# A change to a kernel

A Trainium2 kernel in raw Bass. Each change is traced through the code before it is run; then its result is given, and at the end why.

## The inputs

From the reference program:

~~~python
D_MODEL = 1024
BATCH = 1
SEQ = 256
DEPTH = 2
D_MIX = D_MODEL
N_MIXERS = 4
GROUP_W = D_MIX // N_MIXERS
MLA_HEADS = 4
MLA_V = GROUP_W // MLA_HEADS
MLA_NOPE = MLA_V
MLA_ROPE = MLA_NOPE // 2
MLA_Q_RANK = D_MODEL // 4
MLA_KV_RANK = D_MODEL // 8
ROPE_THETA = 10000.0
MAX_START = 4096
CONV_CH = GROUP_W
CONV_K = 3
GMLP_GROUPS = 4
GMLP_CHUNK = 128
NSA_HEADS = 4
NSA_DH = GROUP_W // NSA_HEADS
CMP_LEN = 32
CMP_STRIDE = 16
CMP_HIDDEN = 4 * NSA_DH
SEL_LEN = 64
N_SELECT = 16
WINDOW = 512
Q_BLOCK = 128
FORCE_SCORE = 1e4
D_FF = 7 * D_MODEL // 2
N_EXPERTS = 8
TOP_K = 2
EPS = 1e-6
NEG = -1e30
IN_SIZES = (MLA_Q_RANK, MLA_KV_RANK, MLA_ROPE,
            CONV_CH, CONV_CH, CONV_CH,
            GROUP_W, GROUP_W,
            NSA_HEADS * NSA_DH,
            NSA_DH, NSA_DH, NSA_DH, NSA_DH, NSA_DH, NSA_DH,
            NSA_HEADS * 3)
D_IN = sum(IN_SIZES)
kernel_name = 'hybrid_mla_conv_gmlp_nsa_moe'
~~~

The reference program's inputs, by name, type and shape:

~~~text
x: float32 [1, 256, 1024]
positions: int32 [1, 256]
attn_norm: float32 [2, 1024]
w_in: float32 [2, 1024, 2348]
mla_q_norm: float32 [2, 256]
mla_w_uq: float32 [2, 256, 384]
mla_kv_norm: float32 [2, 128]
mla_w_ukv: float32 [2, 128, 512]
conv_w: float32 [2, 3, 256]
gmlp_ln: float32 [2, 256]
gmlp_w_s: float32 [2, 4, 128, 128]
gmlp_b_s: float32 [2, 4, 128]
nsa_pe_k: float32 [2, 32, 64]
nsa_w1_k: float32 [2, 2048, 256]
nsa_w2_k: float32 [2, 256, 64]
nsa_pe_v: float32 [2, 32, 64]
nsa_w1_v: float32 [2, 2048, 256]
nsa_w2_v: float32 [2, 256, 64]
group_norm: float32 [2, 4, 256]
w_o: float32 [2, 1024, 1024]
ffn_norm: float32 [2, 1024]
dense_w_gate: float32 [1, 1024, 3584]
dense_w_up: float32 [1, 1024, 3584]
dense_w_down: float32 [1, 3584, 1024]
moe_router: float32 [1, 1024, 8]
moe_w_gate: float32 [1, 8, 1024, 3584]
moe_w_up: float32 [1, 8, 1024, 3584]
moe_w_down: float32 [1, 8, 3584, 1024]
final_norm: float32 [1024]
~~~

## The kernel

This version passes the check below. Parts that the changes do not touch are left out, as marked.

~~~python
from contextlib import ExitStack
import concourse.bass as bass
from concourse import mybir
ALU = mybir.AluOpType
ACT = mybir.ActivationFunctionType
F32 = mybir.dt.float32
F32R = mybir.dt.float32r
I32 = mybir.dt.int32
AX_X = mybir.AxisListType.X
P = 128
EPS = 1e-6
NEG = -1e30
# ... lines 13 to 22 left out
W = 512
RING = 3
PARTS = 3
def hybrid_trunk(nc, x, positions, rope_inv, attn_norm, w_in, mla_q_norm, mla_w_uq, mla_kv_norm, mla_w_ukv,
# ... lines 27 to 29 left out
    _, SEQ, D = x.shape
    L = attn_norm.shape[0]
    NB = SEQ // P
    KT = D // P
    D_IN = w_in.shape[2]
    FF = dense_w_gate.shape[2]
    FS = FF // W
    E = moe_w_gate.shape[1]
# ... lines 38 to 43 left out
    at = [sum(sizes[:i]) for i in range(len(sizes) + 1)]
# ... lines 45 to 50 left out
    ORDER = [(0, 0, 0), (0, 0, 1), (1, 0, 0), (1, 0, 1)]
# ... lines 52 to 54 left out
    PIECES = len(ORDER)
# ... lines 56 to 58 left out
    WIDE = 2 * W
    MOE_CHUNKS = [(c, min(WIDE, FF - c)) for c in range(0, FF, WIDE)]
    MC = len(MOE_CHUNKS)
    M = E * MC
    MOE_ORDER = []
    for m in range(M + 1):
# ... lines 65 to 67 left out
        if m:
            MOE_ORDER += [(2, m - 1, i) for i in range(MOE_CHUNKS[(m - 1) % MC][1] // (W // 2))]
    assert len(MOE_ORDER) == E * PIECES
# ... lines 71 to 78 stand in the diff
        row_at[name] = rows
        rows += n
    assert rows <= P
    with ExitStack() as ctx:
        def sb(name, shape, dt=F32):
            return ctx.enter_context(nc.sbuf_tensor(name, shape, dt))
        def sem(name):
            return ctx.enter_context(nc.semaphore(name))
        bank = [ctx.enter_context(nc.psum_tensor(f"bank{i}", [P, W], F32)) for i in range(8)]
# ... lines 88 to 91 left out
        xs = sb("xs", [P, NB, D])
# ... lines 93 to 105 left out
        iota_s = sb("iota_s", [P, P])
# ... lines 107 to 146 left out
        w8 = sb("w8", [P, E])
# ... lines 148 to 152 left out
        gd = sb("gd", [P, 3, NB])
        rsg = sb("rsg", [P, 3, NB, E])
# ... lines 155 to 160 stand in the diff
        eqm = sb("eqm", [P, E])
        pick = sb("pick", [P, 3 * NB, E])
        col = sb("col", [P, 3 * NB])
        gm = sb("gm", [P, NB, P])
        gg = sb("gg", [P, NB, P])
        ggT = sb("ggT", [P, NB, P])
        keep = sb("keep", [P, NB, E])
        kval = sb("kval", [P, NB, E])
        ksel = sb("ksel", [P, 2, NB, E])
        kgate = sb("kgate", [P, 2, NB])
# ... lines 171 to 177 stand in the diff
        proj = tsb("proj", [P, NB, D_IN])
        gel = tsb("gel", [P, NB, 2 * GW])
# ... lines 180 to 186 left out
        in_h = projecting.enter_context(nc.sbuf_tensor("in_h", [P, 2, KT * W // 2], F32R))
        in_l = projecting.enter_context(nc.sbuf_tensor("in_l", [P, 2, KT * W // 2], F32R))
# ... lines 189 to 205 left out
        part_h = sb("part_h", [P, PARTS, KT * W // 2], F32R)
        part_l = sb("part_l", [P, PARTS, KT * W // 2], F32R)
        xh = sb("xh", [P, KT, SEQ], F32R)
        xl = sb("xl", [P, KT, SEQ], F32R)
# ... lines 210 to 215 stand in the diff
        landed = [sem(f"piece_landed{i}") for i in range(2 * RING)]
        s_hi = sem("high_part_ready")
        s_lo = sem("low_part_ready")
        s_used = sem("piece_used")
# ... lines 220 to 331 left out
        m_sg = sem("moe_silu_ready")
        m_hid = sem("moe_hidden_ready")
        m_hT = sem("moe_hidden_turned")
        m_hTh = sem("moe_hidden_turned_high")
        m_hTl = sem("moe_hidden_turned_low")
        m_gm = sem("moe_slot_matrices_ready")
        m_xep = sem("moe_rows_in_psum")
        m_xe = sem("moe_rows_high")
        m_xl = sem("moe_rows_low")
        m_ggp = sem("moe_gates_turned")
        m_ggT = sem("moe_gates_ready")
        m_ye = sem("moe_out_ready")
        m_ysp = sem("moe_scattered")
        m_add = sem("moe_added")
        m_park = sem("moe_out_parked")
# ... lines 347 to 352 stand in the diff
        def ring_ready(eng, q):
            eng.wait_ge(loaded[q % RING], 16 * (q // RING + 1))
# ... lines 355 to 358 left out
        def piece_ready(eng, f, j):
            eng.wait_ge(landed[j % (2 * RING)], f * (16 * PIECES // (2 * RING)) + 16 * (j // (2 * RING) + 1))
        def past(eng, signal, value):
            if not (isinstance(value, int) and value <= 0):
                eng.wait_ge(signal, value)
        wtile = [ring[:, s, :] for s in range(RING)]
        piece_in = [ring[:, j // 2, (j % 2) * (KT * W // 2):(j % 2 + 1) * (KT * W // 2)] for j in range(2 * RING)]
        def split_schedule(split, silu, product, turned_out):
            for j in range(PIECES + 1):
                if j - PARTS >= 0:
                    part, n, hh = ORDER[j - PARTS]
                    if (part, hh) == (0, 0) and n:
                        turned_out(n - 1)
                    if silu and (part, hh) == (0, 1):
                        silu(n)
                    if product and (part, hh) == (1, 1):
                        product(n)
                if j < PIECES:
                    split(j)
            turned_out(FS - 1)
        AHEAD = ((0, 1), (2,))
        def unless_ahead(f, split):
            def split_rest(j):
                if not (isinstance(f, int) and j in AHEAD[0]):
                    split(j)
            return split_rest
        LAST = M - 1
        def halves(m):
            return MOE_CHUNKS[m % MC][1] // W
        def turn_at(m, half):
# ... lines 389 to 400 stand in the diff
        EARLY = PARTS
# ... lines 402 to 437 left out
        def _(sp):
# ... lines 439 to 455 left out
            def load_mixer(l):
                q = chunk_mix[l]
                for j, (c, n) in enumerate(IN_CHUNKS):
# ... lines 459 to 464 left out
                    if q == 0:
                        sp.dma_start(half_chunk(0, 0, n), src[:, 0:KT // 2, :]).then_inc(s_first, 16)
                        sp.dma_start(half_chunk(0, 1, n), src[:, KT // 2:, :]).then_inc(loaded[0], 16)
# ... lines 468 to 473 left out
                    q += 1
# ... lines 475 to 486 stand in the diff
                    else:
                        src = wd[n * W + hh * W // 2:n * W + (hh + 1) * W // 2, :]
                        k = 2
# ... lines 490 to 512 stand in the diff
            for dst, src in row_loads[1::2]:
                sp.dma_start(dst, src).then_inc(s_rows, 16)
# ... lines 515 to 518 left out
            sp.wait_ge(s_over, 1)
            n_over = sp.value_load(over_i[0:1, 0:1], min_val=0, max_val=MAX_OVER)
# ... lines 521 to 527 stand in the diff
            sp.wait_ge(s_out, 16 * NB)
        @block.gpsimd
        def _(pool):
            pc_n = [0]
            def link(ins):
                pc_n[0] += 1
                ins.then_inc(s_pchain, 1)
                pool.wait_ge(s_pchain, pc_n[0])
# ... lines 536 to 556 left out
            for b in range(NB):
                link(pool.affine_select(out=cmask[:, b, :], in_=cmask[:, b, :], compare_op=ALU.is_ge, fill=NEG,
                                        base=b * P - (CMP_LEN - 1), pattern=[[-CMP_STRIDE, 16]],
                                        channel_multiplier=1))
# ... lines 561 to 566 stand in the diff
                pool.tensor_tensor(dst, src, neghalf[:, 0:n], ALU.pow).then_inc(signal, 1)
            for l in range(L):
# ... lines 569 to 583 left out
                for b in range(NB):
                    pool.wait_ge(s_hms, NB * l + b + 1)
# ... lines 586 to 593 stand in the diff
                past(pool, m_comb, n - NB + 1)
                pool.indirect_dma_start(out=fetched[:, b, :], out_offset=None, in_=parked,
                                        in_offset=bass.IndirectOffsetOnAxis(ap=krow[:, k, b:b + 1], axis=0)
                                        ).then_inc(m_fetch[n], 16)
            pool.wait_ge(s_ms, L + 1)
            root(ms[:, 0:NB], rs[:, 0:NB], NB, s_rs)
        @block.tensor
        def _(pe):
            def mm(o, lhsT, rhs, start, stop):
                return nc.tensor.matmul(o, lhsT, rhs, start=start, stop=stop)
# ... lines 604 to 845 left out
            def output(l):
# ... lines 847 to 863 left out
                for b in range(NB):
                    for j in range(2):
                        for k in (KT - 2, KT - 1):
# ... lines 867 to 873 stand in the diff
                        for k in range(4):
                            last = turn(bank[2 + b if blocks == 2 else 1][:, k * P:(k + 1) * P], hid[:, b, k * P:(k + 1) * P])
# ... lines 876 to 882 stand in the diff
                            past(pe, s_sg, c * FS + n)
                        if (part, hh) == (1, 0):
# ... lines 885 to 955 left out
            def scatter(m):
                pe.wait_ge(s_ye, m + 1)
                for b in range(NB):
                    for half in range(2):
                        last = mm(bank[6 - 2 * b + half][:, :], ggT[:, b, :], ye[:, half * W:(half + 1) * W],
                                  True, True)
                last.then_inc(s_ysp, 1)
            def gather_expert(e, r):
                if e == 0 and r == 0:
# ... lines 965 to 972 stand in the diff
                        last = mm(bank[7 if e else 6 + r][:, k * P:(k + 1) * P], xs[:, b, kk_ * P:(kk_ + 1) * P],
# ... lines 974 to 980 stand in the diff
            def scatter_last(r):
                if r == 0:
                    pe.wait_ge(m_ye, E)
                    pe.wait_ge(m_ggT, 1)
                b, half = divmod(r, 2)
                mm(bank[4 + r][:, :], ggT[:, b, :], ye[:, half * W:(half + 1) * W], True, True).then_inc(m_ysp, 1)
# ... lines 987 to 1007 stand in the diff
                    for half in range(n // W):
                        for k in range(ks):
                            kk_, at_ = i * ks + k, k * n + half * W
                            last = product3(bank[2 * part + half][:, :], xh[:, kk_, cs], xl[:, kk_, cs],
# ... lines 1012 to 1018 stand in the diff
                        for k in range(2):
                            kk_, at_ = 2 * i + k, k * D + side * W
                            hs_ = slice((kk_ % 4) * P, (kk_ % 4 + 1) * P)
                            last = product3(bank[4 + side][:, :], hTh[:, kk_ // 4, hs_], hTl[:, kk_ // 4, hs_],
                                            wh[:, at_:at_ + W], wl[:, at_:at_ + W],
                                            m % MC == 0 and kk_ == 0, m % MC == MC - 1 and kk_ == n // P - 1)
                last.then_inc(s_used, 1)
# ... lines 1026 to 1039 left out
            with pe.Fori(0, MAX_OVER) as i:
                with pe.If(n_over > i):
                    pe.wait_ge(s_ysa, i + 1)
                    gather(i)
# ... lines 1044 to 1050 stand in the diff
            act.wait_ge(s_vz, 1)
            for dst, src in row_loads[0::2]:
                act.dma_start(dst, src).then_inc(s_rows, 16)
            def copy(dst, src, scale=1.0):
                return nc.scalar.activation(dst, src, ACT.Copy, scale=scale)
            sq = [0]
            def square(src, scale, total):
# ... lines 1058 to 1074 left out
            def split(f, j):
                piece_ready(act, f, j)
                past(act, s_used, f * PIECES + (j - PARTS + 1))
                copy(part_h[:, j % PARTS, :], piece_in[j % (2 * RING)]).then_inc(s_hi, 1)
# ... lines 1079 to 1252 left out
                    def ffn(f, blocks, c=0):
                        def silu(n):
                            act.wait_ge(s_used, f * PIECES + (AT[0, n, 1] + 1))
                            past(act, s_hid, c * FS + n)
                            if blocks == 2:
                                act.wait_ge(s_hrs, NB)
                            for b in range(blocks):
                                i = nc.scalar.activation(sg[:, b, :], bank[b][:, :], ACT.Silu,
                                                         scale=rs[:, b:b + 1] if blocks == 2 else 1.0)
                            i.then_inc(s_sg, 1)
                        def turned_out(n):
                            act.wait_ge(s_hT, c * FS + (n + 1))
                            for b in range(blocks):
                                i = copy(hTh[:, b, :], bank[2 + b if blocks == 2 else 1][:, :])
                            i.then_inc(s_hTh, 1)
                        split_schedule(unless_ahead(f, lambda j: split(f, j)), silu, None, turned_out)
# ... lines 1269 to 1273 left out
            def rows_from(m):
                act.wait_ge(s_used, m * PIECES + (E + 2) * PIECES)
                copy(ye[:, 0:W], bank[4][:, :])
                copy(ye[:, W:], bank[5][:, :]).then_inc(s_ye, 1)
# ... lines 1278 to 1283 left out
            def gates_out(n):
                act.wait_ge(s_ggp, n + 1)
# ... lines 1286 to 1295 stand in the diff
                             columns("ffn", KT * (L - 1) + kk_))
                i.then_inc(m_xe, 1)
# ... lines 1298 to 1312 stand in the diff
                act.wait_ge(m_ggp, 1)
                copy(ggT[:, :, :].rearrange("p b t -> p (b t)"), bank[7][:, 0:NB * P]).then_inc(m_ggT, 1)
            rows_high(0, 0)
            rows_high(0, 1)
            for j in range(E * PIECES + 1):
# ... lines 1318 to 1322 left out
                if p in GATHER_AT:
                    rows_high(*GATHER_AT[p])
                if p in GATES_AT and GATES_AT[p] == E - 1:
# ... lines 1326 to 1332 stand in the diff
            n_over = act.value_load(over_i[0:1, 0:1], min_val=0, max_val=MAX_OVER)
# ... lines 1334 to 1339 left out
            act.wait_ge(s_h, 2 * L)
            mean_squares()
        @block.vector
        def _(dve):
            ch = [0]
            def link(ins):
                ch[0] += 1
                ins.then_inc(s_chain, 1)
                dve.wait_ge(s_chain, ch[0])
            def tt(o, a, b, op):
                return nc.vector.tensor_tensor(o, a, b, op)
            def ts(o, a, s1, s2, op0, op1=None):
                if op1 is None:
                    return nc.vector.tensor_scalar(o, a, s1, None, op0)
                return nc.vector.tensor_scalar(o, a, s1, s2, op0, op1)
            dve.wait_ge(s_const, 1)
# ... lines 1356 to 1369 stand in the diff
                j, hh = divmod(p, 2)
                dve.wait_ge(s_inh, 2 * NIN * l + p + 1)
                n, k = IN_CHUNKS[j][1], 0 if p else 2
                tt(half_part(in_l, p, n)[:, k:, :], half_chunk(chunk_mix[l] + j, hh, n)[:, k:, :],
                   half_part(in_h, p, n)[:, k:, :].bitcast(F32), ALU.subtract).then_inc(s_inl, 1)
            def first_low(l):
                dve.wait_ge(s_fh, l + 1)
                tt(first[:, 1, :].rearrange("p (k n) -> p k n", k=2), half_chunk(chunk_mix[l], 0, W)[:, 0:2, :],
                   first[:, 0, :].rearrange("p (k n) -> p k n", k=2).bitcast(F32), ALU.subtract).then_inc(s_fl, 1)
# ... lines 1379 to 1394 left out
            for l in range(L):
# ... lines 1396 to 1591 left out
                else:
                    for k in range(KT):
                        if k % 2 == 0:
                            dve.wait_ge(s_xh, k // 2 + 1)
                        i = nc.vector.scalar_tensor_tensor(
                            out=xl[:, k, :], in0=bank[FFN_BANK[k // 2]][:, (k % 2) * SEQ:(k % 2 + 1) * SEQ],
# ... lines 1598 to 1604 stand in the diff
                            past(dve, s_hT, c * FS + n)
                            for b in range(blocks):
                                if blocks == 2:
                                    i = nc.vector.scalar_tensor_tensor(
                                        out=hid[:, b, :], in0=bank[2 + b][:, :], scalar=rs[:, b:b + 1],
                                        in1=sg[:, b, :], op0=ALU.mult, op1=ALU.mult)
                                else:
                                    i = tt(hid[:, b, :], bank[2 + b][:, :], sg[:, b, :], ALU.mult)
                            i.then_inc(s_hid, 1)
                        def turned_out(n):
                            dve.wait_ge(s_hTh, c * FS + (n + 1))
                            for b in range(blocks):
# ... lines 1617 to 1623 stand in the diff
                    for half in range(2):
                        for b in range(NB):
                            tt(h[:, b, half * W:(half + 1) * W], h[:, b, half * W:(half + 1) * W],
                               bank[4 + 2 * b + half][:, :], ALU.add).then_inc(s_hd, 1)
# ... lines 1628 to 1656 left out
            def slots(n, key, done):
                ts(eqm[:, :], key, cnt[:, 0:1], None, ALU.is_equal).then_inc(s_col, 1)
                dve.wait_ge(s_col, COLS * n + 1)
                tt(pick[:, :, :], rsg[:, :, :, :].rearrange("p k b e -> p (k b) e"),
                   eqm[:, None, :].to_broadcast([P, 3 * NB, E]), ALU.mult).then_inc(s_col, 1)
                ts(cnt[:, 0:1], cnt[:, 0:1], 1.0, None, ALU.add).then_inc(s_col, 1)
                dve.wait_ge(s_col, COLS * n + 3)
                nc.vector.tensor_reduce(col[:, :], pick[:, :, :], AX_X, ALU.add).then_inc(s_col, 1)
                dve.wait_ge(s_col, COLS * n + 4)
                for b in range(NB):
                    ts(gm[:, b, :], iota_s[:, :], col[:, b:b + 1], col[:, NB + b:NB + b + 1],
                       ALU.is_equal, ALU.mult)
                    i = ts(gg[:, b, :], iota_s[:, :], col[:, b:b + 1], col[:, 2 * NB + b:2 * NB + b + 1],
                           ALU.is_equal, ALU.mult)
                i.then_inc(done, 1)
# ... lines 1672 to 1680 left out
            def add(m):
                dve.wait_ge(s_ysp, m + 1)
                for b in range(NB):
                    for half in range(2):
                        i = tt(h[:, b, half * W:(half + 1) * W], h[:, b, half * W:(half + 1) * W],
                               bank[6 - 2 * b + half][:, :], ALU.add)
                i.then_inc(s_yadd, 1)
# ... lines 1688 to 1698 stand in the diff
                        out=xl[:, kk_, cs], in0=bank[7 if e else 6 + r][:, k * P:(k + 1) * P],
                        scalar=columns("ffn", KT * (L - 1) + kk_), in1=xh[:, kk_, cs].bitcast(F32),
                        op0=ALU.mult, op1=ALU.subtract)
                i.then_inc(m_xl, 1)
# ... lines 1703 to 1722 stand in the diff
                for k in range(2):
# ... lines 1724 to 1730 left out
            def add_fetched(n):
# ... lines 1732 to 1734 left out
                nc.vector.scalar_tensor_tensor(out=h[:, b, :], in0=fetched[:, b, :], scalar=kgate[:, k, b:b + 1],
                                               in1=h[:, b, :], op0=ALU.mult, op1=ALU.add).then_inc(m_comb, 1)
            def add_last(r):
                dve.wait_ge(m_ysp, r + 1)
                b, half = divmod(r, 2)
                tt(h[:, b, half * W:(half + 1) * W], h[:, b, half * W:(half + 1) * W],
                   bank[4 + r][:, :], ALU.add).then_inc(m_add, 1)
            experts = iota_s[:, 0:E]
            slots(0, experts, m_gm)
            for j in AHEAD[1]:
# ... lines 1745 to 1751 stand in the diff
            link(tt(okey[:, 0, :], okey[:, 0, :], okey[:, 1, :], ALU.mult))
# ... lines 1753 to 1755 left out
            link(nc.vector.tensor_reduce(over_f[:, 1:], over_e[:, :, :], AX_X, ALU.add))
# ... lines 1757 to 1767 stand in the diff
                if p in FETCH_ADD_AT:
# ... lines 1769 to 1777 stand in the diff
                add_last(r)
            dve.wait_ge(m_add, 4)
# ... lines 1780 to 1786 stand in the diff
            with dve.Fori(0, MAX_OVER) as i:
# ... lines 1788 to 1794 stand in the diff
            for b in range(NB):
# ... lines 1796 to 1818 left out
~~~

## The check

Each version is built for the chip and then run in the instruction-level simulator with its race detector on. The run must end, and the outputs must be finite and agree with the reference within bounds. A version can fail by a data race, a semaphore race, a deadlock, NaN or inf, wrong values, a read of memory that it has not written, or a refusal by the build. The simulator fills memory that was never written with NaN and refuses most reads of bytes that still belong to an earlier tile. The race detector takes semaphore waits and drains, with what follows from them, as order. Queue order serves between TensorE's matmuls and transposes, except in the row-tile case below; on another engine it does not order a compute instruction's write after an earlier compute instruction's read, whatever the distance. It also counts as data races, when nothing orders them, two engines on one PSUM bank and 32-partition quadrant, reads included; two matmuls from different row tiles of one tiling mode into one bank and quadrant; and two Pool instructions in which different Q7 cores both read or both write the same 16 partitions, the cores being counted from each operand's start partition. A wait on an engine's compute instruction covers its earlier compute instructions. Most reads of SBUF or PSUM bytes last written under another tensor's name are refused, padding included.

## Change 1, to the kernel above

~~~diff
--- before.py
+++ after.py
@@ -71,8 +71,25 @@
     MOE_AT = {piece: j for j, piece in enumerate(MOE_ORDER)}
     def last_piece(part, m):
         return MOE_AT[part, m, MOE_CHUNKS[m % MC][1] // (W // 2) - 1]
-    SLOTS = P
+    SLOTS, FEW = P, P // 2
+    NARROW = (False, True, False, True, False, True, False, False)
+    NARROWS = sum(NARROW)
+    RANK_AT = [a for a in range(E) if not NARROW[a]] + [a for a in range(E) if NARROW[a]]
     MAX_OVER = 2 * SEQ // (SLOTS + 1)
+    assert len(NARROW) == E and not NARROW[0] and not NARROW[E - 1] and RANK_AT[0] == 0
+    MOE_NARROW = [NARROW[m // MC] for _, m, _ in MOE_ORDER]
+    WIDE_J = [j for j in range(len(MOE_ORDER)) if not MOE_NARROW[j]]
+    WIDE_N = {j: n for n, j in enumerate(WIDE_J)}
+    assert len(WIDE_J) == (E - NARROWS) * PIECES
+    def turns_before(m, low=False):
+        return sum((1 if NARROW[i // MC] else MOE_CHUNKS[i % MC][1] // W) for i in range(m)
+                   if not (low and NARROW[i // MC]))
+    def rounds_before(a, low=False):
+        return sum((1 if NARROW[i] else 2) for i in range(a) if not (low and NARROW[i]))
+    def rows_before(a):
+        return sum((FEW if NARROW[i] else SLOTS) for i in range(a))
+    def parks_before(a):
+        return sum((2 if NARROW[i] else 1) for i in range(a))
     row_at, rows = {}, 0
     for name, n in (("attn", L * KT), ("ffn", L * KT), ("q", L * QR // P), ("kv", L * KVR // P),
                     ("group", L * KT), ("bs", L * 4), ("pe_k", L * 16), ("pe_v", L * 16)):
@@ -155,6 +172,18 @@
         cnt = sb("cnt", [P, 2])
         total = sb("total", [P, E])
         okey = sb("okey", [P, 2, E])
+        rank_key = sb("rank_key", [P, E])
+        rank_at = sb("rank_at", [P, E])
+        row_at_rank = sb("row_at_rank", [P, E])
+        rank_cmp = sb("rank_cmp", [P, E, E])
+        rank_hot = sb("rank_hot", [P, E, E])
+        row_base = sb("row_base", [P, E])
+        rank = sb("rank", [P, E])
+        place = sb("place", [P, E])
+        cap = sb("cap", [P, E])
+        stays = sb("stays", [P, E])
+        order_f = sb("order_f", [P, E])
+        order_i = sb("order_i", [P, E], I32)
         over_e = sb("over_e", [P, MAX_OVER, E])
         over_f = sb("over_f", [P, 1 + MAX_OVER])
         over_i = sb("over_i", [P, 1 + MAX_OVER], I32)
@@ -171,7 +200,7 @@
         krow_f = sb("krow_f", [P, 2, NB])
         krow = sb("krow", [P, 2, NB], mybir.dt.uint32)
         fetched = xT[:, :, :].rearrange("p k t -> p (k t)").rearrange("p (b n) -> p b n", b=NB)
-        parked = nc.dram_tensor("parked", [(E - 1) * P, D], F32).ap()
+        parked = nc.dram_tensor("parked", [rows_before(E - 1), D], F32).ap()
         temporary = ExitStack()
         def tsb(name, shape):
             return temporary.enter_context(nc.sbuf_tensor(name, shape, F32))
@@ -210,6 +239,8 @@
         hTh = sb("hTh", [P, NB, W], F32R)
         hTl = sb("hTl", [P, NB, W], F32R)
         sg = sb("sg", [P, NB, W])
+        xn = sb("xn", [P, KT, FEW])
+        hTn = sb("hTn", [P, W])
         hid = y[:, 1, :].rearrange("p (s n) -> p s n", s=2)
         ye = y[:, 0, :]
         loaded = [sem(f"ring_loaded{i}") for i in range(RING)]
@@ -347,6 +378,7 @@
         m_row = sem("token_rows_known")
         m_fetch = [sem(f"token_rows_fetched{n}") for n in range(2 * NB)]
         m_comb = sem("token_rows_added")
+        m_ord = sem("expert_order_known")
         def columns(name, i):
             c = row_at[name] + i
             return cols[:, c:c + 1]
@@ -389,12 +421,14 @@
             if m == LAST:
                 return MOE_AT[2, m - 1, 1]
             return MOE_AT[0, m + 1, (0, min(2, 2 * halves(m + 1) - 1))[half]]
-        TURN_AT = {turn_at(m, half): (m, half) for m in range(M) for half in range(halves(m))}
+        TURN_AT = {turn_at(m, half): (m, half) for m in range(M)
+                   for half in range(1 if NARROW[m // MC] else halves(m))}
         GATES_AT = {MOE_AT[0, MC * e + 2, 1]: e for e in range(E)}
         ROWS_KNOWN_AT = MOE_AT[0, 1, 1]
         FETCH_ADD_AT = {MOE_AT[part, MC * (E - 1) + 2, i]: 2 * part + i // 2 for part in (0, 1) for i in (1, 3)}
         GATHER_AT = {at: (e + 1, r) for e in range(E - 1)
-                     for r, at in enumerate((MOE_AT[1, MC * e + 2, 1], MOE_AT[2, MC * e + 1, 1]))}
+                     for r, at in enumerate((MOE_AT[1, MC * e + 2, 1], MOE_AT[2, MC * e + 1, 1]))
+                     if r < (1 if NARROW[e + 1] else 2)}
         SILU_AT = {last_piece(0, m): m for m in range(M)}
         MULT_AT = {last_piece(1, m): m for m in range(M)}
         OUT_AT = {last_piece(2, MC * e + MC - 1): e for e in range(E)}
@@ -475,12 +509,12 @@
                 for c in range(0, D, W):
                     load(q, tiled(q), w_o[l, :, c:c + W].rearrange("(k p) n -> p k n", p=P))
                     q += 1
-            def load_ffn(f, l, wg, wu, wd):
+            def load_ffn(f, l, wg, wu, wd, g=0):
                 for j, (part, n, hh) in enumerate(ORDER):
                     if j < 2 * RING:
                         sp.wait_ge(*reader(MIX * (l + 1) - RING + j // 2))
-                    past(sp, s_hi, f * PIECES + (j - 2 * RING + 1))
-                    past(sp, s_lo, f * PIECES + (j - 2 * RING + 1))
+                    past(sp, s_hi, g * PIECES + (j - 2 * RING + 1))
+                    past(sp, s_lo, g * PIECES + (j - 2 * RING + 1))
                     if part < 2:
                         src = (wg, wu)[part][hh * D // 2:(hh + 1) * D // 2, n * W:(n + 1) * W]
                         k = KT // 2
@@ -490,23 +524,33 @@
                     sp.dma_start(piece_in[j % (2 * RING)].rearrange("p (k n) -> p k n", k=k),
                                  src.rearrange("(k p) n -> p k n", p=P)).then_inc(landed[j % (2 * RING)], 16)
             def load_experts():
+                expert = [0] * E
                 for j, (part, m, i) in enumerate(MOE_ORDER):
-                    e, (c, n) = m // MC, MOE_CHUNKS[m % MC]
+                    a, (c, n) = m // MC, MOE_CHUNKS[m % MC]
+                    if a and (part, m, i) == (0, MC * a, 0):
+                        if a == 1:
+                            sp.wait_ge(m_ord, 1)
+                        expert[a] = sp.value_load(order_i[0:1, a:a + 1], min_val=0, max_val=E - 1)
                     if j < 2 * RING:
                         sp.wait_ge(*reader(MIX * L - RING + j // 2))
-                    sp.wait_ge(s_hi, PIECES + j - 2 * RING + 1)
-                    sp.wait_ge(s_lo, PIECES + j - 2 * RING + 1)
+                    elif MOE_NARROW[j - 2 * RING]:
+                        sp.wait_ge(s_used, PIECES + j - 2 * RING + 1)
+                    else:
+                        sp.wait_ge(s_hi, PIECES + WIDE_N[j - 2 * RING] + 1)
+                        sp.wait_ge(s_lo, PIECES + WIDE_N[j - 2 * RING] + 1)
+                    w = (moe_w_gate, moe_w_up, moe_w_down)[part]
+                    w = w[0, bass.ds(expert[a], 1), :, :].rearrange("o k n -> (o k) n") if a else w[0, 0]
                     if part < 2:
                         k = KT * W // 2 // n
-                        src = (moe_w_gate, moe_w_up)[part][0, e, i * k * P:(i + 1) * k * P, c:c + n]
+                        src = w[i * k * P:(i + 1) * k * P, c:c + n]
                     else:
                         k = 2
-                        src = moe_w_down[0, e, c + i * k * P:c + (i + 1) * k * P, :]
+                        src = w[c + i * k * P:c + (i + 1) * k * P, :]
                     sp.dma_start(piece_in[j % (2 * RING)].rearrange("p (k n) -> p k n", k=k),
                                  src.rearrange("(k p) n -> p k n", p=P)).then_inc(landed[j % (2 * RING)], 16)
-            def load_moe(e, f):
+            def load_moe(e, f, g):
                 load_ffn(f, L - 1, *(w[0, bass.ds(e, 1), :, :].rearrange("o k n -> (o k) n")
-                                     for w in (moe_w_gate, moe_w_up, moe_w_down)))
+                                     for w in (moe_w_gate, moe_w_up, moe_w_down)), g)
             for b in range(NB):
                 sp.dma_start(h[:, b, :], x[0, b * P:(b + 1) * P, :]).then_inc(s_x[b], 16)
             sp.wait_ge(s_vz, 1)
@@ -521,7 +565,7 @@
             with sp.Fori(0, MAX_OVER) as i:
                 with sp.If(n_over > i):
                     e = sp.value_load(over_i[0:1, bass.ds(i + 1, 1)], min_val=0, max_val=E - 1)
-                    load_moe(e, i + (E + 1))
+                    load_moe(e, i + (E + 1), i + (E + 1 - NARROWS))
             for b in range(NB):
                 sp.wait_ge(s_y, 2 * L + b + 1)
                 sp.dma_start(out[0, b * P:(b + 1) * P, :], xs[:, b, :]).then_inc(s_out, 16)
@@ -561,6 +605,9 @@
                 link(pool.affine_select(out=cvalid[:, b:b + 1], in_=cvalid[:, b:b + 1], compare_op=ALU.is_ge,
                                         fill=0.0, base=b * P - (CMP_LEN - 1), pattern=[[0, 1]],
                                         channel_multiplier=1))
+            for r, a in enumerate(RANK_AT):
+                pool.memset(rank_at[:, r:r + 1], float(a))
+                pool.memset(row_at_rank[:, r:r + 1], float(rows_before(a)))
             pool.tensor_copy(iota_s[:, :], iota_i[:, :]).then_inc(s_const, 1)
             def root(src, dst, n, signal):
                 link(pool.tensor_scalar(src, src, EPS, None, ALU.add))
@@ -586,8 +633,13 @@
                     root(ms[:, b:b + 1], rs[:, b:b + 1], 1, s_hrs)
             for e in range(E - 1):
                 pool.wait_ge(m_ye, e + 1)
-                pool.dma_start(parked[e * P:(e + 1) * P, :], ye).then_inc(m_park, 16)
-            pool.wait_ge(m_park, 16 * (E - 1))
+                if NARROW[e]:
+                    for side in range(2):
+                        pool.dma_start(parked[rows_before(e):rows_before(e + 1), side * W:(side + 1) * W],
+                                       ye[side * FEW:(side + 1) * FEW, 0:W]).then_inc(m_park, 16)
+                else:
+                    pool.dma_start(parked[rows_before(e):rows_before(e + 1), :], ye).then_inc(m_park, 16)
+            pool.wait_ge(m_park, 16 * parks_before(E - 1))
             pool.wait_ge(m_row, 1)
             for n in range(2 * NB):
                 k, b = divmod(n, 2)
@@ -867,7 +919,7 @@
                             i = mm(bank[WO_BANK[b][j]][:, :], xT[:, k, b * P:(b + 1) * P], tiles[j][:, k, :],
                                    False, k == KT - 1)
                         i.then_inc(s_wo, 1)
-            def ffn(f, blocks, c=0):
+            def ffn(f, blocks, c=0, g=0):
                 def turn_hidden(n):
                     pe.wait_ge(s_hid, c * FS + (n + 1))
                     for b in range(blocks):
@@ -876,7 +928,7 @@
                     last.then_inc(s_hT, 1)
                 def piece(j):
                     part, n, hh = ORDER[j]
-                    pe.wait_ge(s_lo, f * PIECES + (j + 1))
+                    pe.wait_ge(s_lo, g * PIECES + (j + 1))
                     wh, wl = part_h[:, j % PARTS, :], part_l[:, j % PARTS, :]
                     if part < 2:
                         if (part, hh) == (0, 0):
@@ -965,8 +1017,17 @@
                     pe.wait_ge(s_xs, 1)
                 if r == 0:
                     pe.wait_ge(m_gm, e + 1)
-                if e:
-                    pe.wait_ge(m_xl, 2 * e + r)
+                if e and r == 0 and NARROW[e - 1]:
+                    pe.wait_ge(m_xe, rounds_before(e))
+                elif e:
+                    pe.wait_ge(m_xl, rounds_before(e, low=True) + r)
+                if NARROW[e]:
+                    for k in range(KT):
+                        for b in range(NB):
+                            last = mm(bank[7][:, k * FEW:(k + 1) * FEW], xs[:, b, k * P:(k + 1) * P],
+                                      gm[:, b, 0:FEW], b == 0, b == NB - 1)
+                    last.then_inc(m_xep, 1)
+                    return
                 for k in range(KT // 2):
                     for b in range(NB):
                         kk_ = KT // 2 * r + k
@@ -974,7 +1035,7 @@
                                   gm[:, b, :], b == 0, b == NB - 1)
                 last.then_inc(m_xep, 1)
             def turn_gates_last():
-                pe.wait_ge(m_xl, 2 * E)
+                pe.wait_ge(m_xl, rounds_before(E, low=True))
                 for b in range(NB):
                     last = turn(bank[7][:, b * P:(b + 1) * P], gg[:, b, :])
                 last.then_inc(m_ggp, 1)
@@ -987,21 +1048,60 @@
             def turn_moe(m, half):
                 if half == 0:
                     pe.wait_ge(m_hid, m + 1)
-                past(pe, m_hTl, sum(halves(i) for i in range(m)) + half)
-                for k in range(4):
+                if half == 0 and m and NARROW[(m - 1) // MC]:
+                    pe.wait_ge(m_hTh, turns_before(m))
+                else:
+                    past(pe, m_hTl, turns_before(m, low=True) + half)
+                for k in range(MOE_CHUNKS[m % MC][1] // (2 * P) if NARROW[m // MC] else 4):
                     last = turn(bank[6][:, k * P:(k + 1) * P], hid[:, half, k * P:(k + 1) * P])
                 last.then_inc(m_hT, 1)
-            def moe_piece(j):
+            def narrow_piece(j):
                 part, m, i = MOE_ORDER[j]
                 e, n = m // MC, MOE_CHUNKS[m % MC][1]
-                cs = slice((e % 2) * P, (e % 2 + 1) * P)
-                pe.wait_ge(s_lo, PIECES + j + 1)
-                wh, wl = part_h[:, j % PARTS, :], part_l[:, j % PARTS, :]
+                wide = n // 2
+                w = piece_in[j % (2 * RING)]
                 if part < 2:
                     ks = KT * W // 2 // n
                     if i == 0 and part == 0:
                         if m % MC == 0:
-                            pe.wait_ge(m_xl, 2 * (e + 1))
+                            pe.wait_ge(m_xe, rounds_before(e + 1))
+                        pe.wait_ge(m_sg, m)
+                    if i == 0 and part == 1:
+                        pe.wait_ge(m_hid, m)
+                    pe.wait_ge(landed[j % (2 * RING)], 16 * ((PIECES + j) // (2 * RING) + 1))
+                    for k in range(ks):
+                        for t in range(2):
+                            kk_, at_ = i * ks + k, k * n + t * wide
+                            last = mm(bank[2 * part][t * FEW:(t + 1) * FEW, 0:wide], xn[:, kk_, :],
+                                      w[:, at_:at_ + wide], kk_ == 0, kk_ == KT - 1)
+                else:
+                    if i == 0:
+                        pe.wait_ge(m_hTh, turns_before(m + 1))
+                    if i == 0 and m % MC == 0:
+                        pe.wait_ge(m_ye, e)
+                    pe.wait_ge(landed[j % (2 * RING)], 16 * ((PIECES + j) // (2 * RING) + 1))
+                    for k in range(2):
+                        for side in range(2):
+                            kk_, at_ = 2 * i + k, k * D + side * W
+                            t, c = divmod(kk_, wide // P)
+                            last = mm(bank[4][side * FEW:(side + 1) * FEW, :],
+                                      hTn[:, c * P + t * FEW:c * P + (t + 1) * FEW], w[:, at_:at_ + W],
+                                      m % MC == 0 and kk_ == 0, m % MC == MC - 1 and kk_ == n // P - 1)
+                last.then_inc(s_used, 1)
+            def moe_piece(j):
+                part, m, i = MOE_ORDER[j]
+                e, n = m // MC, MOE_CHUNKS[m % MC][1]
+                if NARROW[e]:
+                    narrow_piece(j)
+                    return
+                cs = slice((e % 2) * P, (e % 2 + 1) * P)
+                pe.wait_ge(s_lo, PIECES + WIDE_N[j] + 1)
+                wh, wl = part_h[:, WIDE_N[j] % PARTS, :], part_l[:, WIDE_N[j] % PARTS, :]
+                if part < 2:
+                    ks = KT * W // 2 // n
+                    if i == 0 and part == 0:
+                        if m % MC == 0:
+                            pe.wait_ge(m_xl, rounds_before(e + 1, low=True))
                         past(pe, m_sg, m)
                     if i == 0 and part == 1:
                         past(pe, m_hid, m)
@@ -1012,7 +1112,7 @@
                                             wh[:, at_:at_ + W], wl[:, at_:at_ + W], kk_ == 0, kk_ == KT - 1)
                 else:
                     if i % 2 == 0:
-                        pe.wait_ge(m_hTl, sum(halves(c) for c in range(m)) + i // 2 + 1)
+                        pe.wait_ge(m_hTl, turns_before(m, low=True) + i // 2 + 1)
                     if i == 0 and m % MC == 0:
                         past(pe, m_ye, e)
                     for side in range(2):
@@ -1044,7 +1144,7 @@
                     turn_gates(i)
                     pe.wait_ge(s_xl, i + 5)
                     pe.wait_ge(s_ggT, i + 1)
-                    ffn(i + (E + 1), 1, i + 1)
+                    ffn(i + (E + 1), 1, i + 1, i + (E + 1 - NARROWS))
                     scatter(i)
         @block.scalar
         def _(act):
@@ -1286,10 +1386,15 @@
                 copy(ggT[:, :, :].rearrange("p b t -> p (b t)"), bank[3][:, 0:NB * P]).then_inc(s_ggT, 1)
             def split_moe(j):
                 act.wait_ge(landed[j % (2 * RING)], 16 * ((PIECES + j) // (2 * RING) + 1))
-                act.wait_ge(s_used, PIECES + j - PARTS + 1)
-                copy(part_h[:, j % PARTS, :], piece_in[j % (2 * RING)]).then_inc(s_hi, 1)
+                act.wait_ge(s_used, PIECES + WIDE_J[WIDE_N[j] - PARTS] + 1)
+                copy(part_h[:, WIDE_N[j] % PARTS, :], piece_in[j % (2 * RING)]).then_inc(s_hi, 1)
             def rows_high(e, r):
-                act.wait_ge(m_xep, 2 * e + r + 1)
+                act.wait_ge(m_xep, rounds_before(e) + r + 1)
+                if NARROW[e]:
+                    for k in range(KT):
+                        i = copy(xn[:, k, :], bank[7][:, k * FEW:(k + 1) * FEW], columns("ffn", KT * (L - 1) + k))
+                    i.then_inc(m_xe, 1)
+                    return
                 for k in range(KT // 2):
                     kk_ = KT // 2 * r + k
                     i = copy(xh[:, kk_, (e % 2) * P:(e % 2 + 1) * P], bank[7 if e else 6 + r][:, k * P:(k + 1) * P],
@@ -1298,15 +1403,26 @@
             def moe_silu(m):
                 act.wait_ge(s_used, PIECES + last_piece(0, m) + 1)
                 past(act, m_hid, m)
+                if NARROW[m // MC]:
+                    wide = MOE_CHUNKS[m % MC][1] // 2
+                    nc.scalar.activation(sg[:, 0, 0:wide], bank[0][:, 0:wide], ACT.Silu).then_inc(m_sg, 1)
+                    return
                 for half in range(halves(m)):
                     i = nc.scalar.activation(sg[:, half, :], bank[half][:, :], ACT.Silu)
                 i.then_inc(m_sg, 1)
             def moe_turned(m, half):
-                act.wait_ge(m_hT, sum(halves(i) for i in range(m)) + half + 1)
+                act.wait_ge(m_hT, turns_before(m) + half + 1)
+                if NARROW[m // MC]:
+                    wide = MOE_CHUNKS[m % MC][1] // 2
+                    copy(hTn[:, 0:wide], bank[6][:, 0:wide]).then_inc(m_hTh, 1)
+                    return
                 copy(hTh[:, half, :], bank[6][:, :]).then_inc(m_hTh, 1)
             def moe_out(e):
                 act.wait_ge(s_used, PIECES + last_piece(2, MC * e + MC - 1) + 1)
-                past(act, m_park, 16 * e)
+                past(act, m_park, 16 * parks_before(e))
+                if NARROW[e]:
+                    copy(ye[:, 0:W], bank[4][:, :]).then_inc(m_ye, 1)
+                    return
                 copy(ye[:, 0:W], bank[4][:, :])
                 copy(ye[:, W:], bank[5][:, :]).then_inc(m_ye, 1)
             def moe_gates():
@@ -1326,7 +1442,7 @@
                     moe_gates()
                 if p in OUT_AT:
                     moe_out(OUT_AT[p])
-                if EARLY <= j < E * PIECES:
+                if j in WIDE_N and EARLY <= j:
                     split_moe(j)
             moe_out(E - 1)
             act.wait_ge(s_over, 1)
@@ -1356,14 +1472,16 @@
             link(nc.vector.tensor_reduce(fold[:, :], ident[:, :].rearrange("p (c r) -> p r c", c=4)[:, 0:16, :],
                                          AX_X, ALU.add))
             link(ts(w8[:, :], iota_s[:, 0:E], -1.0, float(E), ALU.mult, ALU.add))
+            link(ts(rank_key[:, :], iota_s[:, 0:E], 0.0, float(1 << 16), ALU.is_equal, ALU.mult))
+            link(tt(rank_key[:, :], rank_key[:, :], w8[:, :], ALU.add))
             def scale_rows(l):
                 dve.wait_ge(s_xp, XB * (3 * l + 2))
                 dve.wait_ge(s_hrs, NB * (l + 1))
                 for b in range(NB):
                     i = ts(xs[:, b, :], h[:, b, :], rs[:, b:b + 1], None, ALU.mult)
                 i.then_inc(s_xs, 1)
-            def split(f, j):
-                dve.wait_ge(s_hi, f * PIECES + (j + 1))
+            def split(g, j):
+                dve.wait_ge(s_hi, g * PIECES + (j + 1))
                 tt(part_l[:, j % PARTS, :], piece_in[j % (2 * RING)], part_h[:, j % PARTS, :].bitcast(F32),
                    ALU.subtract).then_inc(s_lo, 1)
             def in_low(l, p):
@@ -1598,7 +1716,7 @@
                             scalar=columns("ffn", k), in1=xh[:, k, :].bitcast(F32),
                             op0=ALU.mult, op1=ALU.subtract)
                         i.then_inc(s_xl if k % 2 else s_xTv, 1)
-                    def ffn(f, blocks, c=0):
+                    def ffn(f, blocks, c=0, g=0):
                         def product(n):
                             dve.wait_ge(s_sg, c * FS + (n + 1))
                             dve.wait_ge(s_used, f * PIECES + (AT[1, n, 1] + 1))
@@ -1617,7 +1735,7 @@
                                 i = tt(hTl[:, b, :], bank[2 + b if blocks == 2 else 1][:, :],
                                        hTh[:, b, :].bitcast(F32), ALU.subtract)
                             i.then_inc(s_hTl, 1)
-                        split_schedule(unless_ahead(f, lambda j: split(f, j)), None, product, turned_out)
+                        split_schedule(unless_ahead(f, lambda j: split(g, j)), None, product, turned_out)
                     ffn(0, 2)
                     first_low(1)
                     dve.wait_ge(s_used, PIECES)
@@ -1688,11 +1806,12 @@
                 dve.wait_ge(s_yadd, m + 1)
                 dve.sem_inc(s_ysa, 1)
             def split_moe(j):
-                dve.wait_ge(s_hi, PIECES + j + 1)
-                tt(part_l[:, j % PARTS, :], piece_in[j % (2 * RING)], part_h[:, j % PARTS, :].bitcast(F32),
+                n = WIDE_N[j]
+                dve.wait_ge(s_hi, PIECES + n + 1)
+                tt(part_l[:, n % PARTS, :], piece_in[j % (2 * RING)], part_h[:, n % PARTS, :].bitcast(F32),
                    ALU.subtract).then_inc(s_lo, 1)
             def moe_rows_low(e, r):
-                dve.wait_ge(m_xe, 2 * e + r + 1)
+                dve.wait_ge(m_xe, rounds_before(e) + r + 1)
                 for k in range(KT // 2):
                     kk_, cs = KT // 2 * r + k, slice((e % 2) * P, (e % 2 + 1) * P)
                     i = nc.vector.scalar_tensor_tensor(
@@ -1703,20 +1822,25 @@
             def moe_product(m):
                 dve.wait_ge(m_sg, m + 1)
                 dve.wait_ge(s_used, PIECES + last_piece(1, m) + 1)
-                past(dve, m_hT, sum(halves(i) for i in range(m)))
+                past(dve, m_hT, turns_before(m))
+                if NARROW[m // MC]:
+                    wide = MOE_CHUNKS[m % MC][1] // 2
+                    tt(hid[:, 0, 0:wide], bank[2][:, 0:wide], sg[:, 0, 0:wide], ALU.mult).then_inc(m_hid, 1)
+                    return
                 for half in range(halves(m)):
                     i = tt(hid[:, half, :], bank[2 + half][:, :], sg[:, half, :], ALU.mult)
                 i.then_inc(m_hid, 1)
             def moe_turned(m, half):
-                dve.wait_ge(m_hTh, sum(halves(i) for i in range(m)) + half + 1)
+                dve.wait_ge(m_hTh, turns_before(m) + half + 1)
                 tt(hTl[:, half, :], bank[6][:, :], hTh[:, half, :].bitcast(F32), ALU.subtract).then_inc(m_hTl, 1)
             def token_rows():
-                ts(kval[:, :, :], rsg[:, 0], float(SLOTS), None, ALU.is_lt)
-                link(nc.vector.memset(keep[:, :, :], 1.0))
-                link(nc.vector.memset(keep[:, :, E - 1:], 0.0))
-                link(tt(keep[:, :, :], keep[:, :, :], kval[:, :, :], ALU.mult))
-                link(ts(kval[:, :, :], iota_s[:, None, 0:E].to_broadcast(wide), float(P), None, ALU.mult))
-                link(tt(kval[:, :, :], kval[:, :, :], rsg[:, 0], ALU.add))
+                ts(stays[:, :], place[:, :], float(E - 1), None, ALU.is_lt)
+                link(tt(keep[:, :, :], rsg[:, 0], cap[:, None, :].to_broadcast(wide), ALU.is_lt))
+                link(tt(keep[:, :, :], keep[:, :, :], stays[:, None, :].to_broadcast(wide), ALU.mult))
+                link(tt(rank_hot[:, :, :], rank_hot[:, :, :],
+                        row_at_rank[:, None, :].to_broadcast([P, E, E]), ALU.mult))
+                link(nc.vector.tensor_reduce(row_base[:, :], rank_hot[:, :, :], AX_X, ALU.add))
+                link(tt(kval[:, :, :], row_base[:, None, :].to_broadcast(wide), rsg[:, 0], ALU.add))
                 for k in range(2):
                     tt(ksel[:, k], oh[:, k], keep[:, :, :], ALU.mult)
                 link(ts(rt_a[:, :, :], oh[:, 0], 0.0, None, ALU.is_gt))
@@ -1745,7 +1869,24 @@
                 split(1, j)
             moe_rows_low(0, 0)
             moe_rows_low(0, 1)
-            link(ts(okey[:, 0, :], total[:, :], float(SLOTS), None, ALU.is_gt))
+            square = [P, E, E]
+            link(nc.vector.scalar_tensor_tensor(out=rank_key[:, :], in0=total[:, :], scalar=float(E),
+                                                in1=rank_key[:, :], op0=ALU.mult, op1=ALU.add))
+            link(tt(rank_cmp[:, :, :], rank_key[:, None, :].to_broadcast(square),
+                    rank_key[:, :, None].to_broadcast(square), ALU.is_gt))
+            link(nc.vector.tensor_reduce(rank[:, :], rank_cmp[:, :, :], AX_X, ALU.add))
+            link(tt(rank_hot[:, :, :], rank[:, :, None].to_broadcast(square),
+                    iota_s[:, None, 0:E].to_broadcast(square), ALU.is_equal))
+            link(tt(rank_cmp[:, :, :], rank_hot[:, :, :], rank_at[:, None, :].to_broadcast(square), ALU.mult))
+            link(nc.vector.tensor_reduce(place[:, :], rank_cmp[:, :, :], AX_X, ALU.add))
+            link(tt(rank_cmp[:, :, :], place[:, None, :].to_broadcast(square),
+                    iota_s[:, 0:E, None].to_broadcast(square), ALU.is_equal))
+            link(tt(rank_cmp[:, :, :], rank_cmp[:, :, :], iota_s[:, None, 0:E].to_broadcast(square), ALU.mult))
+            link(nc.vector.tensor_reduce(order_f[:, :], rank_cmp[:, :, :], AX_X, ALU.add))
+            nc.vector.tensor_copy(order_i[:, :], order_f[:, :]).then_inc(m_ord, 1)
+            link(ts(cap[:, :], rank[:, :], float(E - NARROWS), float(FEW - SLOTS), ALU.is_ge, ALU.mult))
+            link(ts(cap[:, :], cap[:, :], float(SLOTS), None, ALU.add))
+            link(tt(okey[:, 0, :], total[:, :], cap[:, :], ALU.is_gt))
             link(nc.vector.tensor_tensor_scan(okey[:, 1, :], ones[:, 0:E], okey[:, 0, :], 0.0,
                                               ALU.mult, ALU.add))
             link(nc.vector.tensor_reduce(over_f[:, 0:1], okey[:, 1, :], AX_X, ALU.max))
@@ -1757,11 +1898,11 @@
             nc.vector.tensor_copy(over_i[:, :], over_f[:, :]).then_inc(s_over, 1)
             for j in range(E * PIECES + 1):
                 p = j - PARTS
-                if p in TURN_AT:
+                if p in TURN_AT and not NARROW[TURN_AT[p][0] // MC]:
                     moe_turned(*TURN_AT[p])
                 if p in MULT_AT:
                     moe_product(MULT_AT[p])
-                if p in GATHER_AT:
+                if p in GATHER_AT and not NARROW[GATHER_AT[p][0]]:
                     moe_rows_low(*GATHER_AT[p])
                 if p == ROWS_KNOWN_AT:
                     token_rows()
@@ -1769,9 +1910,9 @@
                     add_fetched(FETCH_ADD_AT[p])
                 if p in GATES_AT and GATES_AT[p] < E - 1:
                     e = GATES_AT[p]
-                    dve.wait_ge(m_xep, 2 * e + 2)
-                    slots(e + 1, experts, m_gm)
-                if EARLY <= j < E * PIECES:
+                    dve.wait_ge(m_xep, rounds_before(e + 1))
+                    slots(e + 1, place[:, :], m_gm)
+                if j in WIDE_N and EARLY <= j:
                     split_moe(j)
             dve.wait_ge(m_comb, 2 * NB)
             for r in range(4):
@@ -1780,7 +1921,7 @@
             dve.sem_inc(s_ysa, 1)
             dve.wait_ge(m_ggp, 1)
             dve.wait_ge(s_col, COLS * E)
-            link(ts(rsg[:, 0], rsg[:, 0], -float(SLOTS), None, ALU.add))
+            link(tt(rsg[:, 0], rsg[:, 0], cap[:, None, :].to_broadcast(wide), ALU.subtract))
             link(nc.vector.memset(cnt[:, :], 1.0))
             dve.wait_ge(s_over, 1)
             n_over = dve.value_load(over_i[0:1, 0:1], min_val=0, max_val=MAX_OVER)
@@ -1788,7 +1929,7 @@
                 with dve.If(n_over > i):
                     slots(i + E, okey[:, 0, :], s_gm)
                     rows_low(i)
-                    ffn(i + (E + 1), 1, i + 1)
+                    ffn(i + (E + 1), 1, i + 1, i + (E + 1 - NARROWS))
                     add(i)
             dve.sem_inc(s_h, 1)
             dve.wait_ge(s_rs, L + 1)
~~~

### Trace

**Step 1. Hunks in order.**
- Constants: FEW=64, positions 1, 3, 5 NARROW, the WIDE_J/WIDE_N tables and the counting helpers.
- New SBUF: rank tensors, `order_i`, `xn`, `hTn`. `parked` gets `rows_before(7)` rows. New semaphore `m_ord`.
- TURN_AT and GATHER_AT lose second entries for narrow positions.
- SP: `g` in `load_ffn`; `load_experts` reads the expert number from `order_i`, with new ring waits.
- Pool: memsets of `rank_at` and `row_at_rank`; two parks per narrow expert.
- PE: narrow gather (bank 7), turn (bank 6), `narrow_piece` (banks 0, 2, 4).
- ACT: narrow rows, silu, turned, out. DVE: ranking, `cap`, new rows, narrow product, skipped low parts.

**Step 2. Ranking arithmetic.** The early key is 65536·(e==0)+(8−e). Then `scalar=float(E)` adds 8·total. The terms 8−e differ, so keys are distinct and expert 0 gets rank 0. `rank_cmp[i,j]` is key[j]>key[i], and its sum over j is the rank. RANK_AT=[0,2,4,6,7,1,3,5], so `place` is a permutation. `order_f[a]` sums i where place[i]==a, which is its inverse. Each rewrite of `rank_cmp` follows a linked reduce. The Pool memsets precede `tensor_copy(iota_s...).then_inc(s_const, 1)`, which DVE waits for; all start at partition 0, so cores agree. `rank_hot` is last overwritten in `token_rows`, after its other use. Closed by the links.

**Step 3. Are three overflow rounds enough now that cap may be 64?** MAX_OVER=512//129=3. Three narrow overflows need ranks 1 to 7 all ≥65: 455 tokens, and one wide at 129 makes 519>512. Two narrow need 390; one wide makes 454, two 518. One narrow needs 325; two wide make 453, three 517. So three suffices. A narrow count is at most 512//5=102, leaving 38 after 64; a wide remainder is at most 128. `rsg` drops by `cap` per expert, and `cnt` restarts at 1 over `okey`. Values agree.

**Step 4. Rows and parking.** `rows_before(7)`=4·128+3·64=704. `kval` is row_base plus position, `keep` needs position<cap and place<7. A narrow park writes `ye[0:64,0:W]` to the left columns and `ye[64:128,0:W]` to the right, matching `bank[4][side * FEW:...]`. ACT waits `16 * parks_before(e)`: 16 for e=1, 48 for e=2, a total reached only when both parks land. Pool waits 160 for all ten. Lines 1724–1730, which form `krow`, are left out; their inputs keep their shapes.

**Step 5. Piece geometry.** Chunks are 1024, 1024, 1024, 512 and PIECES is 42. For n=1024, wide=512 and ks=2; gate columns `k*n + t*wide` go to partitions 64t..64t+63 of bank 0. Four turns give `hTn[:, c*P + t*FEW...]`; `divmod(kk_, 4)` restores row kk_ = 4t+c. For n=512, wide=256, two turns fill 256 columns, and divmod by 2 covers kk_ 0..3. No unwritten column is read.

**Step 6. Are the interleaved accumulation groups t=0 and t=1 safe in one bank?** Each output starts at partition 0 or 64 and spans two quadrants. The Trainium skill's PSUM page states that `first_mm` clears bits over the bank times written quadrants, and groups in different quadrants are independent. K is 128, so there is one row tile. The gather packs eight 64-column blocks in bank 7: each `b==0` clears the bank's bits, but each block's two matmuls are consecutive, so finished data stays. The ring receives fp32 by an SP DMA, which cannot cast (the skill's DMA page), so both operands are fp32.

**Step 7. Ring slots.** Does removing the `s_hi`/`s_lo` waits for j<6 leave a reuse open? The slot's previous holder is a layer-1 mixer chunk, awaited by `reader(MIX*L - RING + j//2)`; the dense pieces lie behind that chunk, whose load waits are left out. For j≥6 a wide predecessor needs both split counts, read by WIDE_N; a narrow one needs `s_used` at PIECES+j−5, PE's own completion. PE waits `landed` for the exact round: j=36 gives 16·(78//6+1)=224. No open reuse on printed lines.

**Step 8. Part slots and totals.** The 210 wide pieces use `WIDE_N % 3`. ACT waits for the third wide piece before: `WIDE_J[WIDE_N[j] - PARTS] + 1`; the least n is 3. After the MoE, `s_hi`=42+210=6·42, and g=i+6 starts there, while `s_used` and `landed` count all pieces and f=i+9 fits 9·42. Both 42 and 210 divide by 3, so overflow's `j % PARTS` continues.

**Step 9. PSUM banks 6 and 7.** Turn m=4 (after wide m=3): `m_hTl` ≥ 2+2+2+1=7, DVE's last read. m=5 follows narrow: `m_hTh` ≥ 7+1=8, ACT's read. m=8 follows m=7: `m_hTh` ≥ 11; its second half waits `m_hTl` ≥ 8. Bank 7: gather 1 waits `m_xl` 2; gather 2 waits `m_xe` 3, then `m_xl` 3 for r=1; gather 7 (after wide) starts at `m_xl` 8; gates wait 10. Each names the bank's final reader.

**Step 10. Banks 0, 2, 4 and their buffers.** Gate m waits `m_sg`≥m, up waits `m_hid`≥m, down waits `m_ye`≥e. ACT overwrites `sg` after `m_hid`≥m, DVE `hid` after `m_hT`≥`turns_before(m)`. `xn` for position 3 follows `m_xep`, a PE completion after position 1's products. `hTn` for m follows `m_hT`, and with gate(m+1) after down(m−1), that completion covers its earlier readers. MOE_ORDER's lines 65–67 and PE's driving loop are partly left out; TURN_AT's positions fit that order.

**Step 11. Does reuse of one `xh` half by 0, 2, 4, 6 overtake readers?** `cs` depends on e%2. Position 2 is gathered at chunk 6, after position 0's gate and up. Position 7 takes the other half while 6 runs. `slots(e+1)` waits `m_xep` ≥ `rounds_before(e+1)`, 2 then 3, before replacing `gm`. Narrow gather reads only columns 0:64. Holds.

**Step 12. Can the engines stall?** ACT at iteration j needs only PE pieces up to j−3, and its split's predecessor is no later than that. SP needs piece j−6. `m_ord` precedes DVE's loop and depends on gathering expert 0, while SP waits for it only before position 1's first load; position 0's loads stand before it. PE down(m) waits a turn copied at iteration turn+3, whereas gate and up of m+1 put at least three pieces between. No cycle.

**Step 13. Operands, names, space.** `wide` inside `moe_product` is local; `token_rows` keeps the outer one, and `square` stays in the vector function. SP reads `order_i` after `m_ord`, which completes after the cast. SBUF growth is about 4.9 KiB per partition; the total cannot be formed from the printed lines. Seven SP values are held as expert numbers; the register limit is not stated by the Trainium skill.

**Step 14. Weighing.** No fault appeared in the traced places. The riskiest new access is PE reading `piece_in` directly while SP reloads the slot; `elif MOE_NARROW[j - 2 * RING]` with its `s_used` wait closes it. Remaining doubt lies with space, SP registers and left-out loops. The forecast is a pass.

Verdict before the run: it passes the check (chance of passing: 83 in 100).

### Result

The version passed the check. It also gave the right result on a Trainium2 chip.

## Why change 1 passed

A near version deadlocked:

~~~text
DeadlockException: Deadlock detected!
simulate(): machine quiescent with 43 timeline(s) still parked — deadlock:
  core 0 I-10422: parked on SemWait { wait: SyncWait { sync_type: semaphore, id: 111, ant_name: Some("piece_used"), wait_mode: sem_ge_imm, wait_value: Some(92), wait_reg: None }, receive_overhead_ns: 8 }
  core 0 I-12392: parked on SemWait { wait: SyncWait { sync_type: semaphore, id: 225, ant_name: Some("moe_silu_ready"), wait_mode: sem_ge_imm, wait_value: Some(6), wait_reg: None }, receive_overhead_ns: 11 }
[cut]
~~~

From that version to this one (the hunks that bear on the fault; 7 others are left out):

~~~diff
--- before.py
+++ after.py
@@ -1891,5 +1899,5 @@
             for j in range(E * PIECES + 1):
                 p = j - PARTS
-                if p in TURN_AT and not MOE_NARROW[p]:
+                if p in TURN_AT and not NARROW[TURN_AT[p][0] // MC]:
                     moe_turned(*TURN_AT[p])
                 if p in MULT_AT:
~~~

The easiest break is at a wide/narrow boundary, because a turn is issued during the next chunk's pieces. The rule comes from the code: DVE's low-part count must follow the chunk being turned, not the piece at that index. `turn_at(3, 0)` returns `MOE_AT[0, m + 1, ...]` with m+1=4, so wide chunk 3 is turned on a piece of narrow position 1. `not NARROW[TURN_AT[p][0] // MC]` looks at chunk 3 and keeps DVE's `moe_turned`.

The near version tested `MOE_NARROW[p]`, the piece, and skipped it. `m_hTl` then stays at 2+2+2=6. PE's down piece for chunk 3 waits for `turns_before(m, low=True) + i // 2 + 1` = 7, for ever.

The message fits. With 42 pieces per expert, chunk 3's last down piece is index 49, so `moe_out(0)` on ACT waits `piece_used` at 42+49+1=92, the printed value. DVE runs on to `moe_product(5)`, which waits `m_sg` at 5+1=6, also printed. PE's own wait is likely; the cut message does not show it. The order of gate and up (part of `MOE_ORDER`) is left out but agrees with 92.

The trace in hindsight. Steps 9 and 12 decided it, but neither quotes DVE's guard on `TURN_AT`. Step 9's "7" assumes DVE performs chunk 3's turn, the very thing the near version lost.

Step 7 is false in its example: "PE waits `landed` for the exact round: j=36". Piece 36 belongs to wide position 0, so ACT waits there, in `split_moe`; the value 224 is right.

Step 13 is false: "about 4.9 KiB". Ten [P,E] tensors give 320 bytes, two [P,E,E] 512, `xn` and `hTn` 4096: 4928 bytes, 4.8 KiB.

Step 12 is false in "position 0's loads stand before it": `MOE_ORDER` appends chunk 3's down pieces, 48 and 49, after chunk 4's first gate piece, so SP loads them after its wait for `m_ord`. No cycle follows, because `m_ord` needs the gather of expert 0 and expert loads no later than piece 2 (the `AHEAD` splits), which SP issues before that wait. Its "gate and up of m+1" does not cover the last chunk either, which `turn_at` turns on a down piece of chunk m−1.

Step 2 is false in "Each rewrite of `rank_cmp` follows a linked reduce": the last one, the multiply by `iota_s`, follows a linked comparison. The link orders it all the same.

Steps 4, 7, 10 and 12 lean on left-out lines. The pass settles space and SP registers for this build; the chip run also gave the right result.

To carry over. When a change gives some chunks a shorter path in a skewed schedule, check that each skip tests the chunk being handled, not the piece at whose index it runs, and recount the semaphore across both boundaries.
